# A change to a kernel

A Trainium2 kernel in Tile. Each change is traced through the code before it is run; then its result is given, and at the end why.

## The inputs

From the reference program:

~~~python
D_MODEL = 1024
BATCH = 1
SEQ = 256
DEPTH = 2
D_FF = 2816
NORM_EPS = 1e-6
LRU_WIDTH = 512
LRU_HEADS = 8
LRU_HEAD_DIM = LRU_WIDTH // LRU_HEADS
LRU_CONV_WIDTH = 4
LRU_C = 8.0
MLA_HEADS = 8
QK_NOPE_DIM = 64
QK_ROPE_DIM = 32
V_HEAD_DIM = 64
Q_LORA_RANK = 384
KV_LORA_RANK = 256
ROPE_THETA = 10000.0
Q_BLOCK = 128
CONV_CH = 512
CONV_WIDTH = 31
N_BRANCH = 3
IN_A = 2 * LRU_WIDTH
IN_B = Q_LORA_RANK + KV_LORA_RANK + QK_ROPE_DIM
IN_C = 2 * CONV_CH
IN_G = N_BRANCH * D_MODEL
D_IN = IN_A + IN_B + IN_C + IN_G
MAX_POS_OFFSET = 4096
N_HEADS = 16
HEAD_DIM = 64
ATTN_WIDTH = N_HEADS * HEAD_DIM
DILATED_PATTERNS = ((128, 1), (512, 4), (2048, 16))
N_GROUPS = len(DILATED_PATTERNS)
FOX_Q_BLOCK = 128
ROT_DIM = HEAD_DIM // 4
ROPE_THETA_2 = 500000.0
D_FF_2 = -(-8 * D_MODEL // (3 * 256)) * 256
RMS_EPS = 1e-6
NEG_INF = -1e30
N_MIXERS = 2
N_A_LAYERS = (DEPTH + 1) // 2
N_B_LAYERS = DEPTH // 2
_drawn_inputs = setup_inputs
def setup_inputs(seed=0):
    out = dict(first_inputs(seed))
    for name, value in second_inputs(seed + 1).items():
        if name != "x":
            out[name + "_2"] = value
    return out
def setup_inputs(seed=0):
    import zlib
    import numpy as np
    out = dict(_drawn_inputs(seed))
    spreads = {}
    factors = {'ffn1_norm': 3.658,
     'mix_norm': 2.968,
     'lru_b_gate': 8.0,
     'q_norm': 8.0,
     'kv_norm': 8.0,
     'conv_ln_g': 3.847,
     'conv_ln_b': 3.898,
     'ffn2_norm': 4.258,
     'a_norm_2': 6.989,
     'b_norm_2': 6.551,
     'ffn_norm_2': 2.667,
     'final_norm_2': 2.667}
    for name, (base, spread) in spreads.items():
        noise = np.random.default_rng([zlib.crc32(name.encode()), seed]).standard_normal(out[name].shape)
        drawn = base * np.exp(spread * noise) if base else spread * noise
        out[name] = __import__('jax').numpy.asarray(drawn.astype(out[name].dtype))
    for name, factor in factors.items():
        out[name] = (out[name] * factor).astype(out[name].dtype)
    return out
~~~

## The kernel

This version passes the check below. Parts that the changes do not touch are left out, as marked.

~~~python
import itertools
import math
from contextlib import ExitStack, nullcontext
import numpy as np
import concourse.bass as bass
import concourse.tile as tile
from concourse import mybir
from concourse.masks import make_identity
F32 = mybir.dt.float32
F32R = mybir.dt.float32r
BF16 = mybir.dt.bfloat16
I32 = mybir.dt.int32
AF = mybir.ActivationFunctionType
OP = mybir.AluOpType
AX = mybir.AxisListType
S = 256
D = 1024
# ... lines 18 to 24 left out
NH = 16
HD = 64
NEG = -1e30
EPS = 1e-6
COLS = 1024
# ... lines 30 to 36 stand in the diff
    out = []
    for c, w in _span(0, DFF, 512):
        out += [(c, w), (DFF + c, w)]
    return out
def _win_chunks():
# ... lines 42 to 48 left out
def _dil_chunks():
    out = []
    for g in (1, 2, 0):
        for hf in range(2):
            for t in range(3):
                out.append((g * 3072 + t * 1024 + hf * 512, 512))
    return out
def _fox_chunks():
    out = []
    for hf in range(2):
        for t in range(3):
            out.append((t * 1024 + hf * 512, 512))
    return out + [(3072, 16)]
WSPEC = {
    "ffn1_w1": (D, _ffn_chunks()),
    "ffn1_w2": (DFF, _span(0, D, 512)),
    "w_in": (D, _win_chunks()),
    "lru_w_out": (LRU, _span(0, D, 512)),
    "w_uq": (QR, _span(0, 768, 384)),
    "w_ukv": (KVR, _span(0, 1024, 512)),
    "mla_w_o": (MH * VD, _span(0, D, 512)),
    "conv_w_out": (CC, _span(0, D, 512)),
    "w_out": (D, _span(0, D, 512)),
    "ffn2_w1": (D, _ffn_chunks()),
    "ffn2_w2": (DFF, _span(0, D, 512)),
    "a_w_in_2": (D, _dil_chunks()),
    "a_w_out_2": (D, _span(0, D, 512)),
    "b_w_in_2": (D, _fox_chunks()),
    "b_w_out_2": (D, _span(0, D, 512)),
# ... lines 78 to 89 left out
def _pack_weight(name, W):
    K, chunks = WSPEC[name]
    out = []
    for l in range(W.shape[0]):
        V = W[l].reshape(K // 128, 128, W.shape[2])
# ... lines 95 to 155 left out
FM_AT = 56
TM_AT = {256: 8}
# ... lines 158 to 172 left out
    def matmul(self, *args, **kw):
        self._next(self.tc.nc.tensor.matmul(*args, **kw))
    def transpose(self, *args, **kw):
        self._next(self.tc.nc.tensor.transpose(*args, **kw))
# ... lines 177 to 180 left out
    def tile(self, shape, dtype, name, **kw):
        n = math.prod(shape[1:])
        size = mybir.dt.size(dtype)
        if self.rest is not None and dtype is not F32R:
            return self.rest.tile(list(shape), dtype, name=name, **kw)
        per = self.LINE // size
        if n % per == 0:
            return self.pool.tile(list(shape), dtype, name=name, **kw)
        flat = self.pool.tile([shape[0], -(-n // per) * per], dtype, name=name, **kw)[:, :n]
        if len(shape) == 2:
            return flat
        names = "abcd"[:len(shape) - 1]
        return flat.rearrange(f"p ({' '.join(names)}) -> p {' '.join(names)}", **dict(zip(names, shape[1:])))
class K:
    def __init__(self, ctx, tc, A):
        self.ctx, self.tc, self.nc, self.A = ctx, tc, tc.nc, A
        self.n = 0
        P = lambda n, b=1, **k: Pool(ctx.enter_context(tc.tile_pool(name=n, bufs=b, **k)))
# ... lines 199 to 202 left out
        self.sp = ctx.enter_context(tc.tile_pool(name="sp", bufs=2))
        self.sp.tile([128, 48], F32, name="lead2", bufs=1)
        pp = P("pp", space=bass.MemoryType.PSUM)
        self.bank = pp.tile([128, 8, 512], F32, name="bank")
# ... lines 207 to 225 left out
    def pt(self, role="q"):
        return self.bank[:, self.ring(role), :]
# ... lines 228 to 235 left out
    def row(self, dst, ap, off, n):
        self.nc.sync.dma_start(dst, bass.AP(tensor=ap.tensor, offset=ap.offset + off, ap=[[0, 128], [1, n]]))
    def consts(self):
        nc, A, c = self.nc, self.A, self.const
        self.x = self.xp.tile([128, 2, D], F32, name="x")
        self.ident = c.tile([128, 128], F32, name="ident")
# ... lines 242 to 248 left out
        self.XH = self.xp.tile([128, 8, S], F32R, name="XH")
        self.XL = self.xp.tile([128, 8, S], F32R, name="XL")
# ... lines 251 to 265 left out
    def consts2(self, bufs):
        nc, A = self.nc, self.A
# ... lines 268 to 291 left out
        src = ang
        for c in (c1, c2, c3):
            nc.vector.scalar_tensor_tensor(r, k, -c, src, op0=OP.mult, op1=OP.add)
            src = r
# ... lines 296 to 302 left out
    def slab(self, name, l, chunk, k0, n, at=0):
        nc = self.nc
        w = WSPEC[name][1][chunk][1]
        ap = self.A[name]
        off = _offset(name, l, chunk, k0)
        with self.tc.high_priority():
            raw = self.wp.tile([128, COLS], F32, name="raw", bufs=5)
            H, L = (self.wp.tile([128, COLS + 64], F32R, name=n, bufs=3)[:, at:] for n in "HL")
            nw = n * w
            with self.tc.issue_after(self.ahead.ins):
                nc.sync.dma_start(raw[:, :nw], bass.AP(tensor=ap.tensor, offset=ap.offset + off, ap=[[nw, 128], [1, nw]]))
            self.slabs += 1
            after = self.splits[3 if self.slabs == 1 else 7] if self.slabs in (1, 2) else None
            with self.tc.issue_after(after[0].ins) if after else nullcontext():
                nc.scalar.copy(H[:, :nw], raw[:, :nw])
            with self.tc.issue_after(after[1].ins) if after else nullcontext():
                nc.vector.tensor_sub(L[:, :nw], raw[:, :nw], H[:, :nw].bitcast(F32))
        v = lambda t: t[:, :nw].rearrange("p (k c) -> p k c", k=n)
        return v(H), v(L)
    def post(self, delay, job):
        self.jobs.append((self.now + delay, job))
# ... lines 324 to 327 left out
    def tm(self, name, l, chunks, XH, XL):
        nc = self.nc
        ws = [WSPEC[name][1][c][1] for c in chunks]
        kt = WSPEC[name][0] // 128
        ps = [[self.mm()[:, :w] for _ in range(2)] for w in ws]
        for (k0, n), ci in itertools.product(_kgroups(name, ws[0]), range(len(chunks))):
            H, L = self.slab(name, l, chunks[ci], k0, n, TM_AT.get(ws[ci], 0))
            for t in range(2):
                for k in range(n):
                    a, z = k0 + k == 0, k0 + k == kt - 1
                    xh, xl = (X[:, k0 + k, 128 * t:128 * t + 128] for X in (XH, XL))
                    p = ps[ci][t]
                    self.pe.matmul(p, xh, H[:, k, :], start=a, stop=False)
                    self.pe.matmul(p, xh, L[:, k, :], start=False, stop=False)
                    self.pe.matmul(p, xl, H[:, k, :], start=False, stop=z)
            if k0 + n < kt:
                self.tick()
        return ps
    def fm(self, name, l, chunks, XH, XL):
        nc = self.nc
        kt = WSPEC[name][0] // 128
        ps = [self.mm2() for _ in chunks]
        for k0, n in _kgroups(name, 256):
            for chunk, p in zip(chunks, ps):
                H, L = self.slab(name, l, chunk, k0, n, FM_AT)
                for k in range(n):
                    a, z = k0 + k == 0, k0 + k == kt - 1
                    for j in range(2):
                        wh, wl = H[:, k, 128 * j:128 * j + 128], L[:, k, 128 * j:128 * j + 128]
                        self.pe.matmul(p[:, j, :], wh, XH[:, k0 + k, :], start=a, stop=False)
                        self.pe.matmul(p[:, j, :], wl, XH[:, k0 + k, :], start=False, stop=False)
                        self.pe.matmul(p[:, j, :], wh, XL[:, k0 + k, :], start=False, stop=z)
        return ps
    def transpose_split(self, src, k0, n, OH, OL, ko, gain=None, const=None, dil=1):
        nc = self.nc
        for k in range(0, n, 2):
            m = min(2, n - k)
            p = self.pt()[:, :m * S].rearrange("p (k s) -> p k s", k=m)
            for j in range(m):
                for t in range(2):
                    self.pe.transpose(p[:, j, 128 * t:128 * t + 128],
                                        src[:, t, 128 * (k0 + k + j):128 * (k0 + k + j + 1)], self.ident)
            if gain is None:
                h, lo = OH[:, ko + k:ko + k + m, :], OL[:, ko + k:ko + k + m, :]
                if const is None:
                    nc.scalar.copy(h, p)
# ... lines 374 to 382 left out
                        h, lo = (z.rearrange("p (c i) -> p c i", c=dil) for z in (h, lo))
                        pj = pj.rearrange("p (i c) -> p c i", c=dil)
                    self.splits.append((nc.scalar.activation(h, pj, AF.Copy, scale=g),
                                        nc.vector.scalar_tensor_tensor(lo, pj, g, h.bitcast(F32), op0=OP.mult, op1=OP.subtract)))
# ... lines 387 to 404 stand in the diff
        ms = self.sp.tile([128, 2], F32, name="ms")
        r = self.sp.tile([128, 2], F32, name="r")
        first = not self.splits
        def square(t, h):
            scr = self.sp.tile([128, 512], F32, name="scr", bufs=1)
            nc.scalar.activation(scr, x[:, t, 512 * h:512 * h + 512], AF.Square, accum_out=ss[:, t, h:h + 1])
        for h in range(2):
            self.transpose_split(x, 4 * h, 4, self.XH, self.XL, 4 * h, gain=gain)
# ... lines 413 to 417 left out
        nc.vector.tensor_add(ms, ss[:, :, 0], ss[:, :, 1])
        nc.vector.tensor_scalar(ms, ms, 1.0 / D, EPS, op0=OP.mult, op1=OP.add)
        self.pow_rs(r, ms)
        return r
    def norm_twice(self, row, g1, g2, dil):
        nc, x = self.nc, self.x
        es, p = self.scoped("twice")
        gb = p.tile([128, D], F32, name="gb")
        self.row(gb, self.A[row], 0, D)
        gain = self.sp.tile([128, 8], F32, name="gain2", bufs=1)
        nc.vector.tensor_mul(gain, g1, g2)
        ss = self.sp.tile([128, 2, 2, 2], F32, name="ss2", bufs=1)
        ms = self.sp.tile([128, 2, 2], F32, name="ms2", bufs=1)
        r = self.sp.tile([128, 2, 2], F32, name="r2", bufs=1)
        rr = self.sp.tile([128, 2], F32, name="rr", bufs=1)
        for h in range(2):
            self.transpose_split(x, 4 * h, 4, self.XH, self.XL, 4 * h, gain=gain, dil=dil)
            for i in range(2):
                for t in range(2):
                    xs = x[:, t, 512 * h:512 * h + 512]
                    scr = self.sp.tile([128, 512], F32, name="scr", bufs=1)
                    if i:
                        nc.vector.tensor_mul(xs, xs, gb[:, 512 * h:512 * h + 512])
                    nc.scalar.activation(scr, xs, AF.Square, accum_out=ss[:, i, t, h:h + 1])
        nc.vector.tensor_add(ms, ss[:, :, :, 0], ss[:, :, :, 1])
        nc.vector.tensor_scalar(ms[:, 0], ms[:, 0], 1.0 / D, EPS, op0=OP.mult, op1=OP.add)
        self.pow_rs(r[:, 0], ms[:, 0])
# ... lines 445 to 456 left out
    def ffn(self, gain, w1, w2, l, scale, aside=None):
# ... lines 458 to 463 left out
        HH, HL = (p.tile([128, 22, S], F32R, name=n) for n in ("HH", "HL"))
        hb = [p.tile([128, 2, 512], F32, name=f"h{i}") for i in range(2)]
        tb = [p.tile([128, 2, 512], F32, name=f"t{i}") for i in range(2)]
# ... lines 467 to 483 left out
        for c in range(2):
            ps, = self.tm(w2, l, [c], HH, HL)
# ... lines 486 to 520 left out
    def attend(self, ap, qk, mask, v, nm, den, o, act, local):
# ... lines 522 to 536 left out
        P = ap.tile([128, 384], F32, name="P", bufs=2 if act else 3)[:, :128 * n]
# ... lines 538 to 540 left out
        tp = self.pt("t")[:, :128 * n]
        for b in range(n):
            self.pe.transpose(tp[:, 128 * b:128 * b + 128], P[:, 128 * b:128 * b + 128], self.ident)
        PT = ap.tile([128, 384], F32, name="PT", bufs=2 if act else 3)[:, :128 * n]
# ... lines 545 to 581 left out
    def normalized(self, ap, OH, OL, ko):
        nc = self.nc
        def store(h, o, nm, den):
            rd = ap.tile([128, 2, 2], F32, name="rd", bufs=2)
            O = ap.tile([128, 2, 2, HD], F32, name="O", bufs=2)
# ... lines 587 to 597 left out
    def mixer(self, l):
        nc, x, A = self.nc, self.x, self.A
        self.psum("wide")
        es, p = self.scoped("mix")
        V = lambda n: self.vec(n, l)
        r = self.norm(V("mix_norm"))
        XH, XL = self.XH, self.XL
# ... lines 605 to 613 left out
        nc.vector.tensor_scalar(hv[:, 0:8], V("bC"), 0.5, None, op0=OP.mult)
# ... lines 615 to 628 left out
        pb = p.tile([128, 2, 672], F32, name="pb")
        rb = p.tile([128, S], F32, name="rb")
        rb2 = rb[:, None, :].to_broadcast([128, 2, S])
        ss = p.tile([128, 2, 2], F32, name="ssb")
# ... lines 633 to 640 left out
        ta = p.tile([128, 2, S], F32, name="ta")
        tb = p.tile([128, 2, S], F32, name="tb")
# ... lines 643 to 654 left out
        ycH = p.tile([128, 4, S], F32R, name="ycH")
        ycL = p.tile([128, 4, S], F32R, name="ycL")
        gt = [p.tile([128, 2, D], F32, name=f"gt{i}") for i in range(2)]
        M = gt[0]
# ... lines 659 to 661 left out
        def latent():
            ps = self.tm("w_in", l, [0, 1], XH, XL)
# ... lines 664 to 688 left out
                nc.vector.scalar_tensor_tensor(cpad[:, c, 30:], ta[:, j], V("bC")[:, c:c + 1], tb[:, j], op0=OP.add, op1=OP.mult)
# ... lines 690 to 710 left out
        def queries(c):
            ps, = self.tm("w_uq", l, [c], cqH, cqL)
            for t in range(2):
                nc.scalar.activation(q[:, t, 4 * c:4 * c + 4, :].rearrange("p h d -> p (h d)"), ps[t], AF.Copy, scale=rqs[:, t:t + 1])
        def keys(c):
            ps, = self.tm("w_ukv", l, [c], ckH, ckL)
# ... lines 717 to 725 left out
        def lru_gate(c):
# ... lines 727 to 736 left out
            nc.scalar.activation(th, rt, AF.Tanh, scale=spos[:, c:c + 1], bias=spos[:, c:c + 1])
            nc.scalar.activation(a2, aT, AF.Square)
            nc.vector.scalar_tensor_tensor(a2, a2, 1.0, th, op0=OP.add, op1=OP.mult)
        def lru():
            nc.scalar.activation(cs, cs, AF.Sqrt)
            nc.vector.tensor_mul(it4, it4, cs)
            for c in range(4):
                nc.vector.tensor_tensor_scan(xa[:, c], at4[:, c], it4[:, c], 0.0, op0=OP.mult, op1=OP.add)
# ... lines 745 to 747 left out
        def pump(n):
            for c, tap in taps[:n]:
                nc.vector.scalar_tensor_tensor(acc[:, c], cpad[:, c, tap:tap + S], dww[:, tap, c:c + 1], acc[:, c],
                                               op0=OP.mult, op1=OP.add)
            del taps[:n]
        mean = rb
        def conv_norm():
            pm = self.pt()[:, :S]
# ... lines 756 to 759 left out
            nc.scalar.activation(cs, acc, AF.Square)
        rl = p.tile([128, 2], F32, name="rl")
        def conv_var():
            pv = self.pt()[:, :2]
# ... lines 764 to 766 left out
            nc.vector.tensor_scalar(rl, pv, 1.0 / CC, EPS, op0=OP.mult, op1=OP.add)
            self.pow_rs(rl, rl)
        def conv_out():
            self.bcast(mean, rl)
            nc.vector.tensor_mul(acc, acc, mean[:, None, :].to_broadcast([128, 4, S]))
            for c in range(4):
                nc.scalar.activation(cs[:, c], acc[:, c], AF.Tanh, scale=hv[:, 12 + c:13 + c], bias=hv[:, 16 + c:17 + c])
                nc.scalar.activation(acc[:, c], acc[:, c], AF.Identity, scale=V("lng")[:, c:c + 1], bias=V("lnb")[:, c:c + 1])
                nc.vector.scalar_tensor_tensor(acc[:, c], cs[:, c], 1.0, acc[:, c], op0=OP.add, op1=OP.mult)
                nc.scalar.activation(ycH[:, c], acc[:, c], AF.Copy, scale=0.5)
                nc.vector.scalar_tensor_tensor(ycL[:, c], acc[:, c], 0.5, ycH[:, c].bitcast(F32), op0=OP.mult, op1=OP.subtract)
# ... lines 778 to 810 stand in the diff
            "h": lambda i: self.heads(p, [2 * i], q, kf, 96, 0, v, self.normalized(p, oH, oL, 0), act=True),
            "lg": lru_gate, "lru": lru, "pump": pump, "narrow": lambda: self.psum("heads"),
# ... lines 813 to 819 stand in the diff
            steps[name](*([int(arg)] if arg else []))
        self.psum("last")
        self.transpose_split(M, 0, 8, XH, XL, 0, const=0.5)
        self.out_proj("w_out", l, XH, XL)
        es.close()
    def out_proj(self, name, l, OH, OL):
# ... lines 826 to 828 left out
        ps = self.tm(name, l, [0, 1], OH, OL)
        for c in range(2):
            for t in range(2):
                xs = x[:, t, 512 * c:512 * c + 512]
                nc.vector.tensor_add(xs, ps[c][t], xs)
    def final_gain(self, name):
        self.fin = self.scoped("fin")
        p = self.fin[1]
        self.gain = p.tile([128, D], F32, name="g")
        self.xg = p.tile([128, 2, D], F32, name="xg")
# ... lines 839 to 847 stand in the diff
            for h in range(2):
                xs = xg[:, t, 512 * h:512 * h + 512]
                if h:
                    nc.vector.tensor_scalar(xs, xs, r[t], None, op0=OP.mult)
# ... lines 852 to 855 left out
    def qkv(self, p, name, c0, r, r8, w, X=None, scales=None, after_q=None, each=None):
# ... lines 857 to 860 left out
        for i, (dst, s) in enumerate(((q, r8), (k, r), (v, r))):
            ps, = self.tm(name, 0, [c0 + i], *(X or (self.XH, self.XL)))
            if i == 0 and scales is not None:
                scales()
            for t in range(2):
                nc.scalar.activation(dst[:, t, :, :HD], ps[t].rearrange("p (h d) -> p h d", h=8), AF.Copy, scale=s[:, t:t + 1])
            if i == 0 and after_q is not None:
                after_q()
            if each is not None:
# ... lines 870 to 872 left out
    def dilated(self):
# ... lines 874 to 882 left out
        def scales():
# ... lines 884 to 887 left out
            pr = self.pt()[:, :4]
# ... lines 889 to 896 left out
        def copy(i, dst, src):
            if i:
                nc.vector.tensor_scalar(dst, src, one, None, op0=OP.mult)
            else:
                nc.scalar.activation(dst, src, AF.Copy, scale=one)
        def reorder():
            for i, X in enumerate((self.XH, self.XL)):
                for h in range(2):
                    hs = slice(4 * h, 4 * h + 4)
# ... lines 906 to 910 left out
        W = 8 * HD + 16
        dram = es.enter_context(self.tc.tile_pool(name="dram", bufs=2, space=bass.MemoryType.DRAM))
        NM = [{0: p.tile([128, 2, 8], F32, name=f"NM{hf}")} for hf in range(2)]
        DN = [{0: p.tile([128, 2, 8], F32, name=f"DN{hf}")} for hf in range(2)]
        Y = {}
        OH, OL = XP
        def front(q, k, qk, h):
            pb = self.pt()
# ... lines 919 to 923 left out
        def banded(g, dil, hf, q, k):
            X = p.tile([128, 2, W], F32, name="X", bufs=2)
            Xv = X[:, :, :8 * HD].rearrange("p t (h d) -> p t h d", h=8)
            nm, den = X[:, :, 8 * HD:8 * HD + 8], X[:, :, 8 * HD + 8:]
            qk, P, PT = {}, {}, {}
            def T(i):
                qk[i] = [p.tile([128, 512], F32, name="qk", bufs=4) for _ in range(2)]
                for j in range(2):
                    front(q, k, qk[i][j], 4 * i + 2 * j)
            def SC(i):
                P[i] = p.tile([128, 2, 2, 2, 128], F32, name="P", bufs=2)
                sc = [self.pt("s") for _ in range(2)]
                for e in range(2):
                    self.pe.matmul(sc[e], self.identb, self.masks[:, 1 + g, None, :256].to_broadcast([128, 2, 256]),
                                   start=True, stop=False)
                    sc[e] = sc[e].rearrange("p (j t c) -> p j t c", j=2, t=2)
                for j in range(2):
                    for t in range(2):
                        for e in range(2):
                            w = qk[i][j][64 * e:64 * e + 64]
                            self.pe.matmul(sc[e][:, j, t], w[:, 128 * t:128 * t + 128], w[:, 256 + 128 * t:384 + 128 * t],
                                           start=False, stop=j == t == 1)
                for e in range(2):
                    hs = slice(4 * i + e, 4 * i + 4, 2)
                    top = nm[:, :, hs].rearrange("p t h -> p h t")
                    nc.vector.tensor_reduce(top, sc[e], axis=AX.X, op=OP.max, negate=True)
                    nc.vector.tensor_add(P[i][:, e], sc[e], top[:, :, :, None].to_broadcast([128, 2, 2, 128]))
                    nc.scalar.activation(P[i][:, e], P[i][:, e], AF.Exp)
                for e in range(2):
                    hs = slice(4 * i + e, 4 * i + 4, 2)
                    nc.vector.tensor_reduce(den[:, :, hs].rearrange("p t h -> p h t"), P[i][:, e], axis=AX.X, op=OP.add)
            def U(i):
                PT[i] = p.tile([128, 2, 2, 2, 128], F32, name="PT", bufs=2)
                for e in range(2):
                    tp = self.pt().rearrange("p (j t c) -> p j t c", j=2, t=2)
                    for j in range(2):
                        for t in range(2):
                            self.pe.transpose(tp[:, j, t], P[i][:, e, j, t], self.ident)
                    nc.vector.tensor_copy(PT[i][:, e], tp)
            def V(i, v):
                o = self.pt("o").rearrange("p (t h d) -> p t h d", t=2, h=4)
                for j in range(2):
                    for e in range(2):
                        for t in range(2):
                            self.pe.matmul(o[:, t, 2 * j + e, :], PT[i][:, e, j, t], v[:, t, 4 * i + 2 * j + e, :], start=True, stop=True)
                nc.scalar.copy(Xv[:, :, 4 * i:4 * i + 4, :], o)
            def leave():
                T = dram.tile([S, W], F32, name=f"T{g}")
                c = dil // 2
                for t in range(2):
                    nc.gpsimd.dma_start(T.rearrange("(i c) w -> c i w", c=dil)[c * t:c * t + c], X[:, t, :])
                y = p.tile([128, 2, W], F32, name=f"Y{g}", bufs=2)
                nc.gpsimd.dma_start(y, T.rearrange("(t p) w -> p t w", p=128))
# ... lines 977 to 983 stand in the diff
            qk, P, PT, O = {}, {}, {}, {}
            spans = ((1, 0, 2, 0), (0, 2, 3, 0))
            keys = (0, 1, 0)
            def T(i):
                qk[i] = p.tile([128, 512], F32, name="qk", bufs=4)
                front(q, k, qk[i], 2 * i)
            def SC(i):
                P[i] = p.tile([128, 2, 2, 2, 128], F32, name="P", bufs=2).rearrange("p a b c d -> p (a b c d)")[:, :768].rearrange("p (h c) -> p h c", h=2)
                sc = [self.pt("s")[:, :384] for _ in range(2)]
                for e in range(2):
                    self.pe.matmul(sc[e], self.identb, self.masks[:, 1], start=True, stop=False)
                for t, a, b, c in spans:
                    for e in range(2):
                        w = qk[i][64 * e:64 * e + 64]
                        self.pe.matmul(sc[e][:, 128 * a:128 * b], w[:, 128 * t:128 * t + 128],
                                       w[:, 256 + 128 * c:256 + 128 * (c + b - a)], start=False, stop=b == 3)
                for e in range(2):
                    h = 2 * i + e
                    for t, a, b, c in spans:
                        nc.vector.tensor_reduce(nm[:, t, h:h + 1], sc[e][:, 128 * a:128 * b], axis=AX.X, op=OP.max, negate=True)
                        nc.scalar.activation(P[i][:, e, 128 * a:128 * b], sc[e][:, 128 * a:128 * b], AF.Exp, bias=nm[:, t, h:h + 1],
                                             accum_out=den[:, t, h:h + 1])
            def U(i):
                PT[i] = p.tile([128, 2, 2, 2, 128], F32, name="PT", bufs=2).rearrange("p a b c d -> p (a b c d)")[:, :768].rearrange("p (h c) -> p h c", h=2)
                for e in range(2):
# ... lines 1009 to 1015 stand in the diff
                    for t, a, b, c in spans:
                        for n in range(a, b):
                            self.pe.matmul(o[:, t, e, :], PT[i][:, e, 128 * n:128 * n + 128], v[:, keys[n], 2 * i + e, :],
                                           start=n == a, stop=n == b - 1)
                hs = slice(2 * i, 2 * i + 2)
                N, Dn = NM[hf], DN[hf]
# ... lines 1022 to 1024 left out
                nc.vector.tensor_tensor(m, N[0][:, :, hs], N[1][:, :, hs], op=OP.min)
                nc.vector.tensor_tensor(m, m, N[2][:, :, hs], op=OP.min)
                for g in range(3):
                    nc.vector.tensor_sub(w[:, g], m, N[g][:, :, hs])
                nc.scalar.activation(w, w, AF.Exp)
                for g in range(3):
                    nc.vector.tensor_mul(d[:, g], w[:, g], Dn[g][:, :, hs])
# ... lines 1032 to 1035 left out
                Os = [p.tile([128, 2, 2, HD], F32, name=f"O{g}", bufs=2 if g else 3) for g in range(3)]
                for g in (1, 2, 0):
                    src, eng = (Y[g, hf][:, :, hs, :], nc.gpsimd) if g else (o, nc.vector)
                    eng.tensor_mul(Os[g], src, w[:, g, :, :, None].to_broadcast([128, 2, 2, HD]))
                nc.gpsimd.tensor_add(Os[1], Os[1], Os[2])
# ... lines 1041 to 1054 stand in the diff
                rest = []
                def each(i, a, q, k, v, g=g, dil=dil, hf=hf, gi=gi, rest=rest):
                    if i < 2:
                        rt = p.tile([128, 512], F32, name="rt", bufs=2)
                        self.rope(rt, a, a, 8, 16 + 8 * g, 8)
                    if i == 1:
                        self.pe.on = True
                        early, late = banded(g, dil, hf, q, k) if g else full(hf, q, k)
                        rest.append(late)
                        for n, job in enumerate(early):
                            self.post((3 if gi or hf else 5) + n, job)
                    if i == 2:
                        if gi == hf == 0:
                            self.psum("pipe")
                        for job in rest[0](v):
                            self.post(2, job)
                self.qkv(p, "a_w_in_2", 6 * gi + 3 * hf, rg[:, g], r8[:, g], HD, X=(XN, None, XP)[g], each=each,
                         **({} if gi or hf else {"scales": scales, "after_q": reorder}))
        self.finish("a_w_out_2", OH, OL)
        es.close()
    def finish(self, name, OH, OL):
        nc = self.nc
        def add(c, ps):
            for t in range(2):
                xs = self.x[:, t, 512 * c:512 * c + 512]
                nc.vector.tensor_add(xs, ps[t], xs)
        def slab_products(c, k0, ps, a, z):
            H, L = self.slab(name, 0, c, k0, 2)
            for k in range(2):
                for t in range(2):
                    xh, xl = (Z[:, k0 + k, 128 * t:128 * t + 128] for Z in (OH, OL))
                    self.pe.matmul(ps[t], xh, H[:, k, :], start=a and k == 0, stop=False)
                    self.pe.matmul(ps[t], xh, L[:, k, :], start=False, stop=False)
                    self.pe.matmul(ps[t], xl, H[:, k, :], start=False, stop=z and k == 1)
        for c in range(2):
            ps = [self.bank[:, b] for b in ((0, 1), (2, 0))[c]]
            for k0 in (0, 2):
                slab_products(c, k0, ps, k0 == 0, k0 == 2)
                if k0 == 2:
                    add(c, ps)
                self.tick()
        acc = [[self.bank[:, b] for b in bs] for bs in ((1, 3), (2, 0))]
        for k0 in (4, 6):
            for c in range(2):
                slab_products(c, k0, acc[c], k0 == 4, k0 == 6)
                if k0 == 6:
                    add(c, acc[c])
# ... lines 1102 to 1104 left out
    def fox(self):
# ... lines 1106 to 1108 left out
        r = self.norm(self.vec("b_norm", 0))
        r8 = p.tile([128, 2], F32, name="r8")
        nc.vector.tensor_scalar(r8, r, HD ** -0.5, None, op0=OP.mult)
        bf = p.tile([128, NH], F32, name="bf")
# ... lines 1113 to 1123 stand in the diff
            nc.vector.scalar_tensor_tensor(z, z, 0.0, l1p.rearrange("p (t h) -> p t h", t=2), op0=OP.min, op1=OP.subtract)
        def running():
            pc = self.pt()[:, :2 * NH].rearrange("p (t h) -> p t h", t=2)
            self.pe.matmul(pc[:, 0], self.tri, z[:, 0], start=True, stop=True)
# ... lines 1128 to 1130 left out
        OH = p.tile([128, 8, S], F32R, name="OH")
        OL = p.tile([128, 8, S], F32R, name="OL")
        RC = p.tile([128, NH, S], F32, name="RC")
        dram = es.enter_context(self.tc.tile_pool(name="dramf", bufs=1, space=bass.MemoryType.DRAM))
        def rows():
            running()
            pb = self.pt()[:NH, :S]
            for t in range(2):
                self.pe.transpose(pb[:, 128 * t:128 * t + 128], cum[:, t, :], self.ident)
            ct = p.tile([NH, S], F32, name="ct")
            nc.scalar.activation(ct, pb, AF.Copy, scale=-1.0)
            C = dram.tile([NH, S], F32, name="C")
            nc.gpsimd.dma_start(C, ct)
            for hf in range(2):
                nc.gpsimd.dma_start(RC[:, 8 * hf:8 * hf + 8], C[8 * hf:8 * hf + 8].rearrange("h s -> (h s)")[None].to_broadcast([128, 8 * S])
# ... lines 1146 to 1148 left out
        def pairs(hf, q, k):
            qk, P, PT, O, den = {}, {}, {}, {}, {}
            def T(i):
                qk[i] = p.tile([128, 512], F32, name="qk", bufs=3)
                pb = self.pt()
                for n, src in enumerate((q, k)):
                    for t in range(2):
                        self.pe.transpose(pb[:, 256 * n + 128 * t:256 * n + 128 * t + 128],
# ... lines 1157 to 1163 stand in the diff
                w = [qk[i][64 * e:64 * e + 64] for e in range(2)]
                for e in range(2):
                    self.pe.matmul(sc[e][:, 128:], self.identb, self.masks[:, 0, 128:], start=True, stop=False)
                for n, t in ((1, 1), (2, 0), (0, 1)):
                    for e in range(2):
                        self.pe.matmul(sc[e][:, 128 * n:128 * n + 128], w[e][:, 128 * t:128 * t + 128],
                                       w[e][:, 256 + 128 * keys[n]:384 + 128 * keys[n]], start=n == 0, stop=n != 1)
                for e in range(2):
                    h = 8 * hf + 2 * i + e
                    for t, a, b in spans:
                        s = P[i][:, e, 128 * a:128 * b]
                        nc.vector.scalar_tensor_tensor(s, sc[e][:, 128 * a:128 * b], cum[:, t, h:h + 1], RC[:, h, :128 * (b - a)],
                                                       op0=OP.add, op1=OP.add)
                        nc.vector.tensor_reduce(nm[:, t, e:e + 1], s, axis=AX.X, op=OP.max, negate=True)
                        nc.scalar.activation(s, s, AF.Exp, bias=nm[:, t, e:e + 1], accum_out=den[i][:, t, e:e + 1])
            def U(i):
                PT[i] = p.tile([128, 2, 384], F32, name="PT", bufs=2)
                for e in range(2):
# ... lines 1182 to 1188 stand in the diff
                    for t, a, b in spans:
                        for n in range(a, b):
                            self.pe.matmul(o[:, t, e, :], PT[i][:, e, 128 * n:128 * n + 128], v[:, keys[n], 2 * i + e, :],
                                           start=n == a, stop=n == b - 1)
                rd = p.tile([128, 2, 2], F32, name="rd", bufs=2)
                O[i] = p.tile([128, 2, 2, HD], F32, name="O", bufs=2)
# ... lines 1195 to 1210 stand in the diff
            def each(i, a, q, k, v, hf=hf, late=late):
                if i == 1:
                    self.pe.on = True
# ... lines 1214 to 1225 stand in the diff
STAGES = ("f1", "mix", "f2") * 2 + ("dil", "g0", "fox", "g1", "n2")
def body(tc, A, stages=STAGES):
    with ExitStack() as ctx:
        k = K(ctx, tc, A)
        k.consts()
        cnt = {}
        if stages[0] != "f1":
            with tc.tile_pool(name="setup", bufs=1) as p:
                p = Pool(p)
                k.consts2([p.tile([128, 1024], F32, name=f"s{i}") for i in range(3)])
        for i, s in enumerate(stages):
# ... lines 1237 to 1253 left out
            elif s == "n2":
                k.final_norm(A["out"])
        if "n2" not in stages:
            k.nc.sync.dma_start(A["out"].rearrange("o (t p) d -> p (o t) d", p=128), k.x)
def pack(inputs):
    i = {k: np.asarray(v) for k, v in inputs.items()}
    out = {}
    for name in ("x", "positions", "b_in", "conv_b_out", "final_norm", "final_norm_2", "b_f_2"):
# ... lines 1262 to 1268 left out
def kernel(**inputs):
# ... lines 1270 to 1273 left out
    A = {n: nc.dram_tensor("in_" + n, a.shape, mybir.dt.from_np(a.dtype), kind="ExternalInput").ap()
         for n, a in arrays.items()}
    A["out"] = nc.dram_tensor("out_0", (1, S, D), F32, kind="ExternalOutput").ap()
# ... lines 1277 to 1280 left out
~~~

## The check

Each version is built for the chip and then run in the instruction-level simulator with its race detector on. The run must end, and the outputs must be finite and agree with the reference within bounds. A version can fail by a data race, a semaphore race, a deadlock, NaN or inf, wrong values, a read of memory that it has not written, or a refusal by the build. The simulator fills memory that was never written with NaN and refuses most reads of bytes that still belong to an earlier tile. Tile gives a tile its slot at its first write; tiles of one tag take their slots in the order in which the code first writes them, while other ready work may be reordered; a deadlock over slots is found when the kernel is built.

## Change 1, to the kernel above

~~~diff
--- before.py
+++ after.py
@@ -30,7 +30,7 @@
 WARM = 3
 ORDER = ("rb glu:0 conv4:0 glu:1 latent conv4:1 lt gelu:0 pump:43 gelu:1 k:0 q:0 rk q:1 rq pump:6 lg:0 narrow "
          "gB:0 lg:1 k:1 pump:5 lg:2 lg:3 h:0 lru pump:14 gB:1 gA:0 h:1 h:2 h:3 gA:1 yB:0 yA:0 gC:0 yB:1 "
-         "pump:52 cn cv yA:1 co gC:1 yC:0 yC:1")
+         "pump:52 cn cv yA:1 co bC:0 gC:1 yC:0 bC:1 yC:1")
 def _span(a, b, w):
     return [(c, min(w, b - c)) for c in range(a, b, w)]
 def _ffn_chunks():
@@ -387,18 +387,6 @@
     def pow_rs(self, out, ms):
         n = ms.shape[-1]
         self.nc.gpsimd.tensor_tensor(out, ms, self.half[:, 0:1].to_broadcast([128, n]), op=OP.pow)
-    def norm_scale(self, t):
-        nc, x = self.nc, self.x
-        ss = self.sp.tile([128, 2], F32, name="ss1")
-        ms = self.sp.tile([128, 1], F32, name="ms1")
-        r = self.sp.tile([128, 1], F32, name="r1")
-        for h in range(2):
-            scr = self.sp.tile([128, 512], F32, name="scr", bufs=1)
-            nc.scalar.activation(scr, x[:, t, 512 * h:512 * h + 512], AF.Square, accum_out=ss[:, h:h + 1])
-        nc.vector.tensor_add(ms, ss[:, 0:1], ss[:, 1:2])
-        nc.vector.tensor_scalar(ms, ms, 1.0 / D, EPS, op0=OP.mult, op1=OP.add)
-        self.pow_rs(r, ms)
-        return r
     def norm(self, gain):
         nc, x = self.nc, self.x
         ss = self.sp.tile([128, 2, 2], F32, name="ss")
@@ -778,33 +766,34 @@
         bg = {}
         def gate(b, i, n):
             j = (1, 0, 2)[i]
-            if n == 0:
-                bg[0] = p.tile([128, D], F32, name="bg", bufs=1)
-                self.row(bg[0], A["b_in"], l * 5792 + 2720 + 1024 * j, D)
+            bias = p.tile([128, 512], F32, name="bg", bufs=2)
+            self.row(bias, A["b_in"], l * 5792 + 2720 + 1024 * j + 512 * n, 512)
+            if i == 2:
+                bg[n] = p.tile([128, 512], F32, name="bg", bufs=2)
+                self.row(bg[n], A["conv_b_out"], l * D + 512 * n, 512)
             g = gt[b]
             ns = slice(512 * n, 512 * n + 512)
             ps, = self.tm("w_in", l, [10 + 2 * i + n], XH, XL)
             for t in range(2):
-                nc.vector.scalar_tensor_tensor(g[:, t, ns], ps[t], r[:, t:t + 1], bg[0][:, ns], op0=OP.mult, op1=OP.add)
+                nc.vector.scalar_tensor_tensor(g[:, t, ns], ps[t], r[:, t:t + 1], bias, op0=OP.mult, op1=OP.add)
             nc.scalar.activation(g[:, :, ns], g[:, :, ns], AF.Tanh, scale=0.5)
-        def combine(name, b, YH, YL, n, bias=None):
+        def gate_bias(n):
+            ns = slice(512 * n, 512 * n + 512)
+            tb = ta.rearrange("p j s -> p (j s)")
+            for t in range(2):
+                m = M[:, t, ns]
+                nc.gpsimd.tensor_add(m, m, bg[n])
+                nc.gpsimd.tensor_mul(tb, gt[1][:, t, ns], bg[n])
+                nc.gpsimd.tensor_add(m, m, tb)
+        def combine(name, b, YH, YL, n):
             g = gt[b]
             ns = slice(512 * n, 512 * n + 512)
             ps, = self.tm(name, l, [n], YH, YL)
             for t in range(2):
-                gs, src = g[:, t, ns], ps[t]
-                if bias is not None:
-                    y = ta.rearrange("p j s -> p (j s)")
-                    nc.vector.tensor_add(y, ps[t], bias[:, ns])
-                    src = y
-                nc.vector.scalar_tensor_tensor(gs, gs, 1.0, src, op0=OP.add, op1=OP.mult)
+                gs = g[:, t, ns]
+                nc.vector.scalar_tensor_tensor(gs, gs, 1.0, ps[t], op0=OP.add, op1=OP.mult)
                 if b:
                     nc.vector.tensor_add(M[:, t, ns], M[:, t, ns], gs)
-        def combine_c(n):
-            if n == 0:
-                bg[1] = p.tile([128, D], F32, name="bg", bufs=1)
-                self.row(bg[1], A["conv_b_out"], l * D, D)
-            combine("conv_w_out", 1, ycH, ycL, n, bias=bg[1])
         steps = {
             "rb": lambda: self.bcast(rb, r), "latent": latent, "lt": latent_t, "glu": glu, "conv4": conv4, "gelu": gelu, "q": queries, "k": keys,
             "rq": rope_q, "rk": rope_k,
@@ -813,7 +802,7 @@
             "cn": conv_norm, "cv": conv_var, "co": conv_out,
             "gB": lambda n: gate(0, 0, n), "gA": lambda n: gate(1, 1, n), "gC": lambda n: gate(1, 2, n),
             "yB": lambda n: combine("mla_w_o", 0, oH, oL, n), "yA": lambda n: combine("lru_w_out", 1, yaH, yaL, n),
-            "yC": combine_c,
+            "yC": lambda n: combine("conv_w_out", 1, ycH, ycL, n), "bC": gate_bias,
         }
         for step in ORDER.split():
             name, _, arg = step.partition(":")
@@ -839,9 +828,20 @@
         self.row(self.gain, self.A[name], 0, D)
     def final_norm(self, out):
         nc, x, g, xg = self.nc, self.x, self.gain, self.xg
-        r = [self.norm_scale(t) for t in range(2)]
+        ss = self.sp.tile([128, 2, 2], F32, name="ss")
+        pre = self.sp.tile([128, 2], F32, name="pre", bufs=1)
+        ms = self.sp.tile([128, 2], F32, name="ms")
+        r = [self.sp.tile([128, 1], F32, name=f"rf{t}", bufs=1) for t in range(2)]
         for h in range(2):
             hs = slice(512 * h, 512 * h + 512)
+            for t in range(2):
+                scr = self.sp.tile([128, 512], F32, name="scr", bufs=1)
+                nc.scalar.activation(scr, x[:, t, hs], AF.Square, accum_out=ss[:, t, h:h + 1])
+                if h:
+                    nc.vector.scalar_tensor_tensor(ms[:, t:t + 1], ss[:, t, 1:2], 1.0 / D, pre[:, t:t + 1], op0=OP.mult, op1=OP.add)
+                    self.pow_rs(r[t], ms[:, t:t + 1])
+                else:
+                    nc.vector.tensor_scalar(pre[:, t:t + 1], ss[:, t, 0:1], 1.0 / D, EPS, op0=OP.mult, op1=OP.add)
             for t in range(2):
                 nc.vector.tensor_mul(xg[:, t, hs], x[:, t, hs], g[:, hs])
         for t in range(2):
@@ -977,7 +977,7 @@
                 Y[g, hf] = y[:, :, :8 * HD].rearrange("p t (h d) -> p t h d", h=8)
                 NM[hf][g] = y[:, :, 8 * HD:8 * HD + 8]
                 DN[hf][g] = y[:, :, 8 * HD + 8:]
-            early = [lambda: T(0), lambda: (T(1), SC(0)), lambda: (U(0), SC(1))]
+            early = [lambda: T(0), lambda: (T(1), SC(0)), lambda: (SC(1), U(0))]
             return early, lambda v: [lambda: (V(0, v), U(1)), lambda: (V(1, v), leave())]
         def full(hf, q, k):
             nm, den = NM[hf][0], DN[hf][0]
@@ -1009,7 +1009,7 @@
                     tp = self.pt()[:, :384]
                     for b in range(3):
                         self.pe.transpose(tp[:, 128 * b:128 * b + 128], P[i][:, e, 128 * b:128 * b + 128], self.ident)
-                    nc.vector.tensor_copy(PT[i][:, e], tp)
+                    (nc.vector.tensor_copy if e else nc.scalar.copy)(PT[i][:, e], tp)
             def V(i, v):
                 o = self.bank[:, 7, 256 * (i % 2):256 * (i % 2) + 256].rearrange("p (t h d) -> p t h d", t=2, h=2)
                 for e in range(2):
@@ -1041,14 +1041,14 @@
                 nc.vector.tensor_add(Os[0], Os[0], Os[1])
                 O[i] = Os[0].rearrange("p t h d -> p t (h d)")
             def R(i):
-                pb = self.bank[:, 4:6, 384:512]
+                pb = self.pt()[:, :S].rearrange("p (t s) -> p t s", t=2) if i % 2 else self.bank[:, 4:6, 384:512]
                 for t in range(2):
                     self.pe.transpose(pb[:, t], O[i][:, t], self.ident)
                 h, lo = (z[:, 4 * hf + i].rearrange("p (t s) -> p t s", t=2) for z in (OH, OL))
                 nc.scalar.copy(h, pb)
                 nc.vector.tensor_sub(lo, pb, h.bitcast(F32))
-            early = [lambda: T(0), lambda: (T(1), SC(0)), lambda: (U(0), SC(1), T(2))]
-            return early, lambda v: [lambda: (V(0, v), U(1), SC(2), T(3)), lambda: (V(1, v), U(2), SC(3)),
+            early = [lambda: T(0), lambda: (T(1), SC(0)), lambda: (T(2), SC(1), U(0))]
+            return early, lambda v: [lambda: (T(3), SC(2), V(0, v), U(1)), lambda: (SC(3), V(1, v), U(2)),
                                      lambda: (V(2, v), R(0), U(3)), lambda: (V(3, v), R(1)), lambda: R(2), lambda: R(3)]
         for gi, (g, dil) in enumerate(((1, 4), (2, 16), (0, 1))):
             for hf in range(2):
@@ -1113,11 +1113,22 @@
         self.row(bf, self.A["b_f_2"], 0, NH)
         cum = p.tile([128, 2, NH], F32, name="cum")
         z = p.tile([128, 2, NH], F32, name="z")
+        zt = p.tile([NH, S], F32, name="zt")
         def forget():
+            ps = self.pt()[:NH, :S]
+            H, L = self.slab("b_w_in_2", 0, 6, 0, 8)
+            for k in range(8):
+                self.pe.matmul(ps, H[:, k, :], self.XH[:, k, :], start=k == 0, stop=False)
+                self.pe.matmul(ps, L[:, k, :], self.XH[:, k, :], start=False, stop=False)
+                self.pe.matmul(ps, H[:, k, :], self.XL[:, k, :], start=False, stop=k == 7)
+            nc.vector.tensor_copy(zt, ps)
+        def gates():
             e = p.tile([128, 2, NH], F32, name="e")
-            ps, = self.tm("b_w_in_2", 0, [6], self.XH, self.XL)
-            for t in range(2):
-                nc.vector.scalar_tensor_tensor(z[:, t], ps[t], r[:, t:t + 1], bf, op0=OP.mult, op1=OP.add)
+            ps = self.pt()[:, :2 * NH].rearrange("p (t h) -> p t h", t=2)
+            for t in range(2):
+                self.pe.transpose(ps[:, t], zt[:, 128 * t:128 * t + 128], self.ident[:NH, :NH])
+            for t in range(2):
+                nc.vector.scalar_tensor_tensor(z[:, t], ps[:, t], r[:, t:t + 1], bf, op0=OP.mult, op1=OP.add)
             nc.vector.scalar_tensor_tensor(e, z, -1.0, z, op0=OP.mult, op1=OP.max)
             nc.scalar.activation(e, e, AF.Exp, scale=-1.0)
             l1p = self.log1p_exp(p, e.rearrange("p t h -> p (t h)"), 2 * NH, "lf")
@@ -1157,7 +1168,7 @@
                                           src[:, t, 2 * i:2 * i + 2, :].rearrange("p h d -> p (h d)"), self.ident)
                 nc.scalar.copy(qk[i], pb)
             def SC(i):
-                P[i] = p.tile([128, 2, 384], F32, name="P", bufs=2)
+                P[i] = p.tile([128, 2, 384], F32, name="P", bufs=3)
                 nm = p.tile([128, 2, 2], F32, name="nm", bufs=2)
                 den[i] = p.tile([128, 2, 2], F32, name="den", bufs=3)
                 sc = [self.pt("s")[:, :384] for _ in range(2)]
@@ -1182,7 +1193,7 @@
                     tp = self.pt()[:, :384]
                     for n in range(3):
                         self.pe.transpose(tp[:, 128 * n:128 * n + 128], P[i][:, e, 128 * n:128 * n + 128], self.ident)
-                    nc.scalar.copy(PT[i][:, e], tp)
+                    (nc.vector.tensor_copy if e else nc.scalar.copy)(PT[i][:, e], tp)
             def V(i, v):
                 o = self.bank[:, 7, 256 * (i % 2):256 * (i % 2) + 256].rearrange("p (t h d) -> p t h d", t=2, h=2)
                 for e in range(2):
@@ -1195,16 +1206,17 @@
                 nc.vector.reciprocal(rd, den[i])
                 nc.vector.tensor_mul(O[i], o, rd[:, :, :, None].to_broadcast([128, 2, 2, HD]))
             def R(i):
-                pb = self.bank[:, 4:6, 384:512]
+                pb = self.pt()[:, :S].rearrange("p (t s) -> p t s", t=2) if i % 2 else self.bank[:, 4:6, 384:512]
                 for t in range(2):
                     self.pe.transpose(pb[:, t], O[i][:, t].rearrange("p h d -> p (h d)"), self.ident)
                 h, lo = (z[:, 4 * hf + i].rearrange("p (t s) -> p t s", t=2) for z in (OH, OL))
                 nc.scalar.copy(h, pb)
                 nc.vector.tensor_sub(lo, pb, h.bitcast(F32))
-            early = [lambda: T(0), lambda: (SC(0), T(1)), lambda: (U(0), SC(1), T(2))]
-            return early, lambda v: [lambda: (V(0, v), U(1), SC(2), T(3)), lambda: (V(1, v), U(2), SC(3)), lambda: (V(2, v), R(0), U(3)),
-                                     lambda: (V(3, v), R(1)), lambda: R(2), lambda: R(3)]
+            early = [lambda: T(0), lambda: (T(1), SC(0)), lambda: (T(2), SC(1))]
+            return early, lambda v: [lambda: (T(3), SC(2), U(0)), lambda: (V(0, v), SC(3), U(1)), lambda: (V(1, v), U(2)),
+                                     lambda: (V(2, v), R(0), U(3)), lambda: (V(3, v), R(1)), lambda: (R(2), R(3))]
         forget()
+        self.post(2, gates)
         self.post(5, rows)
         for hf in range(2):
             late = []
@@ -1214,12 +1226,12 @@
                     early, rest = pairs(hf, q, k)
                     late.append(rest)
                     for n, job in enumerate(early):
-                        self.post((3 if hf else 5) + n, job)
+                        self.post((2 if hf else 5) + n, job)
                 if i == 2:
                     if hf == 0:
                         self.psum("pipe")
                     for job in late[0](v):
-                        self.post(2, job)
+                        self.post(2 - hf, job)
             self.qkv(p, "b_w_in_2", 3 * hf, r, r8, HD, each=each)
         self.finish("b_w_out_2", OH, OL)
         es.close()
~~~

### Trace

1. The hunks in order.
 - `ORDER` gains `bC:0` and `bC:1`.
 - `norm_scale` goes, with tags ss1, ms1, r1.
 - `gate` takes half-row tiles on tag bg (now bufs=2). `gate_bias` adds the conv bias on GpSimd through `ta`. `combine` loses its bias.
 - `final_norm` gets its own sums: ss, pre, ms, rf0, rf1.
 - `banded` and `full` reorder jobs; `full`'s U splits copies between engines; its odd R moves to `self.pt()`.
 - `fox`: `forget` builds [16,256] into `zt`, and `gates` transposes it. P goes to bufs=3, U splits its copies, odd R moves to `self.pt()`, and jobs and delays shift.

2. Does bg deadlock or hand out stale bytes? Old size was 4096 B in one slot; new is 2 x 2048 B.
 - gB:0, gB:1, gA:0 and gA:1 each take one slot, read by their own two vector instructions.
 - gC:0 takes `bias`, then `bg[0]`. The last reader of `bg[0]` is `bC:0`, which stands before `gC:1` in `ORDER`.
 - gC:1 then takes two slots, whose holders' readers (the vector ops of gC:0 and the GpSimd ops of bC:0) were already written. bC:0 needs the tanh of gC:0 and M from yB:0 and yA:0, all earlier.
 
 There is no cycle. The DMA fills both tiles before any read.

3. Is the algebra kept? Old: M += (g+1)(ps+b). New: bC adds b, then g*b, and yC adds (g+1)ps. bC:n must see g before yC:n overwrites it: `bC:0 gC:1 yC:0 bC:1 yC:1` gives that for both halves. `ta` flattens to 512 fp32, matching the half. All three GpSimd operands are in SBUF, which that engine may touch. The second add reads `tb` from the preceding GpSimd multiply; Tile tracks both, and each core reads only its own partitions.

4. `final_norm`: h=0 writes `pre` = ss0/D + EPS for both t. At h=1, ms = ss1/D + pre, then `pow_rs(r[t], ms[:, t:t+1])` with n=1. Each column of `ss` is written by its Square's accum_out before it is read. The sum is the old one. The `r[t]` read kept in `tensor_scalar(xs, xs, r[t], None` is still [128,1]. No printed caller of `norm_scale` remains.

5. `forget`: chunk 6 is `(3072, 16)`, K=1024, so n=8, nw=128 and `H[:, k, :]` is [128,16]. With `XH[:, k, :]` [128,256] the product is [16,256], within one bank. start is set at k=0 only and stop at the last product of k=7; nothing ticks inside. The call fixes one group of 8 k-tiles; `_kgroups` is left out, but 8*16=128 is well inside COLS=1024. DVE copies PSUM to `zt`. In `gates`, `zt[:, 128t:128t+128]` is [16,128] and `ident[:16,:16]` matches, so `ps[:, t]` is [128,16], tokens on partitions as `r[:, t:t+1]` needs. `gates` is due at 2 and `rows` at 5, so z precedes `running()`.

6. Do the reordered P slots lock?
 - `banded`: SC(0), SC(1), U(0) holds two P tiles, with bufs=2.
 - `full`: SC(0) and SC(1) take both; U(0) frees one at the end of the third early job; SC(2) takes it; U(1) closes that same job; SC(3) then takes the other. Every allocation follows the reader that frees it.
 - qk (4 slots): T(2) and T(3) are the third and fourth tiles of the group.

7. `fox` slots.
 - P: SC(0), SC(1), SC(2) fill three; U(0) follows SC(2) in that job; SC(3) comes next job.
 - den (3): `V(0, v), SC(3)` puts the reciprocal of den[0] before den[3] is written.
 - qk (3): T(3) follows SC(0).
 - PT (2): U(2) follows V(0), U(3) follows V(1).
 - O (2): V(2)'s multiply wants O[0]'s slot, and R(0) is written after it in the same job. R(0)'s transposes need only O[0] and the identity, not O[2], and its bank 4:6 has no holder waiting on O[2]. The PE can therefore proceed; the pair is untouched by the diff.
 
 P grows 3072 B and zt 1 KiB; the total cannot be formed.

8. Does `finish` still read written OH? k0=4 reads rows 4 and 5, from R(0) and R(1) of hf=1; k0=6 reads R(2), R(3). In `fox` R(1) moves from... the old list has R(1) fourth; checked against the diff, the old third job is (V2,R0,U3) and the fourth (V3,R1); the new fourth and fifth hold them. The delay drops from 2 to `2 - hf` = 1 for hf=1, and early drops from 3+n to 2+n, so early finishes one tick sooner. At one job per tick R(1) lands on the same tick. R(2) and R(3) merge into the sixth, where R(3) stood before among six, now a tick sooner. `tick` itself is left out.

9. Does odd R through `pt()` land in an open accumulator? `finish` holds banks 0,1,2 first and opens bank 3 at k0=4; R(3) is emitted between k0=4 and k0=6 if ticks stand there. The avoidance of bank 3 in the first half hints that it belongs to the q ring. The Trainium skill's PSUM page says a first_mm write clears a bank's bits, so a transpose into bank 3 would corrupt the sum.
 Counting q calls in `full`: T0 to T2 are 0–2, U(0) 3,4, T3 5, U(1) 6,7, U(2) 8,9, U(3) 10,11, R(1) 12, R(3) 13. `fox` gives T 0–3, U 4–11, R(1) 12, R(3) 13. `banded` uses 8. R(1) and R(3) are calls 12 and 13, so with two q banks they always get different ones; all totals are even, so these are the same in both layers. R(1) comes before bank 3 opens. Which bank R(3) gets rests on the left-out `psum` tables; nothing printed shows a collision.

10. Engine splits in U: ScalarE for e=0 and VectorE for e=1 read successive q-ring tiles and write separate halves of PT; Tile serializes same-bank pairs of two engines within the tensor. V reads both halves after them.

11. Weighing: slots, algebra, shapes and first writes all close on printed lines. The riskiest new access is R(3)'s `self.pt()` during `finish`; being q calls 12 and 13, one after the other on two q banks, keeps it off R(1)'s bank, though the bank names are not printed. The forecast is a pass, with wrong values as the residue.

Verdict before the run: it passes the check (chance of passing: 75 in 100).

### Result

The version passed the check.

## Why change 1 passed

A near version read memory that it had not written, or went out of bounds:

~~~text
RuntimeError: Attempt to read data for sbuf tensor OH_14335 (id: 2117) accessed memory that's potentially conflicting with
  - HH_12938 (line 188, 
~~~

From that version to this one:

~~~diff
--- before.py
+++ after.py
@@ -1232,5 +1232,5 @@
                         self.psum("pipe")
                     for job in late[0](v):
-                        self.post(2, job)
+                        self.post(2 - hf, job)
             self.qkv(p, "b_w_in_2", 3 * hf, r, r8, HD, each=each)
         self.finish("b_w_out_2", OH, OL)
~~~

The place most easily broken is `finish` reading OH and OL before `pairs` has written them. For hf=1, `late` posts six jobs. Splitting SC, U and V further apart moved R(0) from third to fourth, R(1) from fourth to fifth and R(2) from fifth to sixth; R(3) stays sixth.

`self.post(2 - hf, job)` makes the hf=1 delay 1. If one job leaves per tick (`tick` is left out), R(0) to R(3) fall at ticks 4, 5, 6, 6 after the post, against 4, 5, 6, 7 in the earlier passing version.

With `self.post(2, job)` they would fall at 5, 6, 7, 7. `finish` reads row pairs in order: `for k0 in (0, 2)`, four ticks, then `for k0 in (4, 6)`. For hf=1, R(i) writes row 4+i, so k0=4 reads what R(0) and R(1) write. Row 5 is the likely unwritten one: in the earlier passing version R(1) at tick 5 and R(3) at tick 7 were in time, which clears row 4 at tick 5 and rows 6 and 7 at tick 7.

The near run's message names a read of `OH_14335` over bytes of `HH_12938`, an `ffn` tile's name: fox's OH, as the only line that differs is in `fox`, with bytes not yet written there. The rule, from the check text above, is that most reads of bytes still belonging to an earlier tile are refused.

On a chip. No chip run of this version is shown, and a pass in the simulator leaves that open.

The trace in hindsight. The forecast was right. Step 8 decided it: it asked whether `finish` reads written OH and found R(1) on the same tick, 2+3 against 1+4. It did not say that R(1) at delay 2 would be a tick late, and step 11 named R(3)'s bank as the riskiest access instead of this order.



Step 8 rested on the left-out `tick`. Step 9 rested on the left-out ring tables; its q counts of 14, 14 and 8 recount correctly, but "the same in both layers" depends on other `pt()` calls, some left out, and bank 3 as a q bank was a guess. The pass shows no collision in the simulator; it does not say which bank R(3) gets.

To carry over. When stages of a job list that runs inside a matmul's ticks are spread out, recount the tick of each job that writes an operand against the tick at which the closing loop reads that row.
